# A change to a kernel

A Trainium2 kernel in raw Bass. Each change is traced through the code before it is run; then its result is given, and at the end why.

## The inputs

From the reference program:

~~~python
D_MODEL = 1024
BATCH = 1
SEQ = 512
DEPTH = 2
CHUNK = 64
N_MIXERS = 2
GLA_HEADS = 4
GLA_DK = D_MODEL // 2
GLA_DV = D_MODEL
GLA_DK_HEAD = GLA_DK // GLA_HEADS
GLA_DV_HEAD = GLA_DV // GLA_HEADS
GLA_GATE_RANK = 16
GLA_GATE_TAU = 16.0
GLA_IN_WIDTH = 2 * GLA_DK + 2 * GLA_DV + GLA_GATE_RANK
ATT_HEADS = 16
ATT_HEAD_DIM = D_MODEL // ATT_HEADS
LEFT_CHUNKS = 8
BAND = (LEFT_CHUNKS + 1) * CHUNK
MAX_REL = 128
N_REL = 2 * MAX_REL + 1
D_FF = 4 * D_MODEL
DEEPNORM_ALPHA = (2.0 * DEPTH) ** 0.25
DEEPNORM_BETA = (8.0 * DEPTH) ** -0.25
LN_EPS = 1e-5
RMS_EPS = 1e-6
NEG_INF = -1e30
N_GLA_LAYERS = (DEPTH + 1) // 2
N_ATT_LAYERS = DEPTH // 2
HGRN_HEADS = 4
HGRN_KEY = 128
HGRN_VAL = 128
HGRN_KW = HGRN_HEADS * HGRN_KEY
HGRN_VW = HGRN_HEADS * HGRN_VAL
HGRN_CHUNK = 64
POOL_WINDOWS = (2, 4, 8, 16)
POOL_GROUP = 128
POOL_WIDTH = POOL_GROUP * len(POOL_WINDOWS)
FOX_HEADS = 16
FOX_HEAD_DIM = 64
FOX_WIDTH = FOX_HEADS * FOX_HEAD_DIM
FOX_BLOCK = 128
N_ODD = DEPTH // 2
def setup_inputs(seed=0):
    out = dict(first_inputs(seed))
    for name, value in second_inputs(seed + 1).items():
        if name != "x":
            out[name + "_2"] = value
    return out
def setup_inputs(seed=0):
    import zlib
    import numpy as np
    out = dict(_drawn_inputs(seed))
    spreads = {}
    factors = {'gla_b_gk': 6.422,
     'gla_g_norm': 8.0,
     'att_b_in': 7.44,
     'att_rel_bias': 7.17,
     'norm_g_2': 2.943,
     'ada_b_2': 2.992,
     'hgrn_lb_2': 7.488,
     'hgrn_onorm_g_2': 7.82,
     'pool_scale_2': 8.0,
     'fox_qnorm_g_2': 8.0,
     'fox_knorm_g_2': 8.0}
    for name, (base, spread) in spreads.items():
        noise = np.random.default_rng([zlib.crc32(name.encode()), seed]).standard_normal(out[name].shape)
        drawn = base * np.exp(spread * noise) if base else spread * noise
        out[name] = __import__('jax').numpy.asarray(drawn.astype(out[name].dtype))
    for name, factor in factors.items():
        out[name] = (out[name] * factor).astype(out[name].dtype)
    return out
~~~

## The kernel

This version passes the check below. Parts that the changes do not touch are left out, as marked.

~~~python
from contextlib import ExitStack
import concourse.bass as bass
from concourse import mybir
F32 = mybir.dt.float32
F32R = mybir.dt.float32r
U32 = mybir.dt.uint32
ALU = mybir.AluOpType
ACT = mybir.ActivationFunctionType
AX = mybir.AxisListType.X
P = 128
SEQ = 512
D = 1024
ST = SEQ // P
KT = D // P
COLS = 512
HK = 4
FF = 4 * D
FB = FF // COLS
CH = 64
NC = SEQ // CH
DEPTH = 2
# ... lines 22 to 31 left out
RING = 4
# ... lines 33 to 40 left out
def build(nc, T, out):
    ctx = ExitStack()
    def sb(name, shape, dt=F32, where=None):
        return (where or ctx).enter_context(nc.sbuf_tensor(name, shape, dt))
    def sem(name):
        return ctx.enter_context(nc.semaphore(name))
    with ctx:
        banks = ctx.enter_context(nc.psum_tensor("bank", [P, 8, COLS], F32))
        bank = [banks[:, i, :] for i in range(8)]
# ... lines 50 to 52 left out
        xT = sb("xT", [P, 2, KT, SEQ], F32R, where=x_ctx)
# ... lines 54 to 57 left out
        u32 = sb("u32", [P, 2, SEQ])
        vrow = u32[:, :, :].rearrange("p a b -> p (a b)")[:, 0:NV * P].rearrange("p (t n) -> p t n", n=P)
        cols = sb("cols", [P, NV * P])
        ident = sb("ident", [P, P])
        ones = sb("ones", [P, P])
# ... lines 63 to 67 left out
        csil = sb("csil", [P, 16])
        ctmp = sb("ctmp", [P, 16])
        modcol = sb("modcol", [P, 48])
        scol = sb("scol", [P, KT])
        bcol = sb("bcol", [P, KT])
# ... lines 73 to 87 left out
        def col(name, k=0, n=1):
            return cols[:, ROWS[name] + k:ROWS[name] + k + n]
        base, J = {}, 0
# ... lines 91 to 103 left out
        ADA = [kview(T["w_ada"][l]) for l in range(DEPTH)]
        raw_ld = [sem("raw_ld0"), sem("raw_ld1")]
        hi_made = sem("hi_made")
        lo_made = sem("lo_made")
        lo_part = sem("lo_part")
        w_used = sem("w_used")
        dve_step = sem("dve_step")
        act_step = sem("act_step")
        const_made = sem("const_made")
        def sems(stage, *names):
            return [sem(f"{n}_{stage}") for n in names]
        shared = {n: sem(n) for n in ("tr_done", "u_made", "xT_ready")}
        TS = {}
        for n, _ in PANELS:
# ... lines 118 to 120 left out
            TS[s] = {"k0": KT * len(TS), "tok_ready": sem("tok_ready_" + s), "bank_free": sem("bank_free_" + s), **shared}
        tile_done, tile0, var_made, sd_made = sem("tile_done"), {}, sem("var_made"), sem("sd_made")
# ... lines 123 to 130 left out
        ff_ada_ld, res_done = sems("ff", *[f"ada_ld{i}" for i in range(RING)]), sem("res_done")
# ... lines 132 to 135 left out
        def sp_half(sp, j, slot, src, peel=False):
            if not peel:
                sp.wait_ge(lo_made, j - 1)
            sp.dma_start(raw[:, slot], src).then_inc(raw_ld[slot], 16)
# ... lines 140 to 145 left out
        def sp_panels(sp, name, n, extra=None):
# ... lines 147 to 155 left out
        def act_high(act, q, slot, peel=False):
            act.wait_ge(raw_ld[slot], 16 * q + 16)
            if not peel:
                act.wait_ge(w_used, 2 * q + slot - 1)
# ... lines 160 to 166 left out
        def low_ready(pe, j, k):
            if k < HK - 1:
                pe.wait_ge(lo_part, (HK - 1) * j + k + 1)
            else:
                pe.wait_ge(lo_made, j + 1)
        def first_half(pe, j, kind, free, free_at, ts, before={}):
            for k, t in WAVE:
                if (k, t) in before:
                    before[k, t]()
                if t == 0:
                    low_ready(pe, j, k)
                    pe.wait_ge(ts["bank_free"], k + 1)
                if k == 0:
                    pe.wait_ge(free, free_at + t + 1)
                mm = pe_tile(pe, bank[t][:, :], 0, k, k, t, kind, k == 0, False,
                             (ts["xT_ready"], ts["k0"] + k + 1) if t == 0 else None)
            mm.then_inc(w_used, 1)
        def pe_tile(pe, out_ap, slot, k, kk, t, kind, start, stop, low_x=None):
            for n, (a, b) in enumerate([(0, 0), (0, 1), (1, 0)]):
                if a and low_x:
                    pe.wait_ge(*low_x)
                w = wsp[:, slot, b, k, :]
                if kind == "T":
                    l, r = wsp[:, slot, b, k, t * P:t * P + P], xT[:, a, kk, :]
                else:
                    l, r = xT[:, a, kk, t * P:t * P + P], w
                mm = pe.matmul(out_ap, l, r, start=(start and n == 0), stop=(stop and n == 2))
            return mm
        def pe_panel(pe, j, bk, kind, free, free_at, ts, first, last, between=None):
            if first:
                first_half(pe, j, kind, free, free_at, ts, {(3, 2): between} if between else {})
            for t, h in LAST_FIRST if last else [(t, h) for h in range(1 if first else 0, 2) for t in range(ST)]:
                if h == 0:
                    pe.wait_ge(free, free_at + t + 1)
                for k in range(HK):
                    if t == 0:
                        low_ready(pe, j + h, k)
                        if first:
                            pe.wait_ge(ts["xT_ready"], ts["k0"] + HK + k + 1)
                    mm = pe_tile(pe, bank[bk + t][:, :], h, k, HK * h + k, t, kind, h == 0 and k == 0, h == 1 and k == HK - 1)
                if t == 3:
                    mm.then_inc(w_used, 1)
                elif h == 1:
                    mm.then_inc(tile_done, 1)
        def pe_panels(pe, name, ts, runs, between=None):
            s = TS[ts]
            i0 = 0
            for kind, pairs in runs:
                def pair(i):
                    for b in range(2):
                        pe_panel(pe, base[name] + 4 * i + 2 * b, 4 * b, kind[b], s["bank_free"], 8 * i + 4 * b, s,
                                 b == 0 and isinstance(i, int), b == 1 and kind == "NN", between)
                if pairs > 1:
                    with pe.Fori(i0, i0 + pairs) as i:
# ... lines 221 to 223 left out
                i0 += pairs
        def wait_tile(eng, name, panel, t):
            if t < 3:
                eng.wait_ge(tile_done, tile0[name] + 3 * panel + t + 1)
            else:
                eng.wait_ge(w_used, base[name] + 2 * panel + 2)
        def act_evac(act, name, ts, i, fn):
            for b in range(2):
                act_ahead(act, name, 2 * i + b, 0)
                for t in range(4):
                    if t == 3 and b == 0:
                        act_ahead(act, name, 2 * i, 1)
# ... lines 236 to 249 stand in the diff
                pe.wait_ge(s["tok_ready"], 1 + k // HK)
                if k == 0:
                    pe.wait_ge(mod_made, 4)
                elif k in (2, 3):
                    pe.wait_ge(g_sem["g"], ST + k + 1)
                for t in range(ST):
                    mm = pe.transpose(bank[k][:, t * P:t * P + P], gg[:, t, k * P:k * P + P], ident[:, :])
                mm.then_inc(s["tr_done"], 1)
        def pe_transposes_hgrn(pe, ks):
            s = TS["mid_even_out"]
            for k in ks:
                if k in (0, 3, KT - 1):
                    pe.wait_ge(s["tok_ready"], {0: 1, 3: 2, KT - 1: 3}[k])
                elif k == 2:
                    pe.wait_ge(h_sem["pc"], 4)
                at = k * P - 3 * P if 3 <= k < KT - 1 else COLS + min(k, 3) * P
                for t in range(ST):
                    mm = pe.transpose(bank[k][:, t * P:t * P + P], tok[:, t, at:at + P], ident[:, :])
                mm.then_inc(s["tr_done"], 1)
        def pe_transposes_by_tile(pe, ts, need, ahead, between=None):
# ... lines 270 to 279 left out
            for k in range(KT):
# ... lines 281 to 286 left out
                turn(k, ST - 1).then_inc(s["tr_done"], 1)
        def act_transposed(act, ts, scale, bias, at_half=None):
            s = TS[ts]
            for k in range(KT):
# ... lines 291 to 300 stand in the diff
                    act.wait_ge(s["xT_ready"], s["k0"] + k - 1)
                kw = {}
                if scale is not None:
# ... lines 304 to 311 stand in the diff
            dve.wait_ge(s["bank_free"], k + 1)
            dve.tensor_tensor(xT[:, 1, k], u32[:, k % 2], xT[:, 0, k].bitcast(F32), ALU.subtract)\
               .then_inc(s["xT_ready"], 1)
        def dve_transposed(dve, ts, at_half=None):
            for k in range(KT):
                if k == HK and at_half:
                    at_half()
                dve_split_x(dve, ts, k)
        dcount, acount = [0], [0]
        def dchain(dve, ins):
            ins.then_inc(dve_step, 1)
            dcount[0] += 1
            dve.wait_ge(dve_step, dcount[0])
        def achain(act, ins):
            ins.then_inc(act_step, 1)
            acount[0] += 1
            act.wait_ge(act_step, acount[0])
        def sp_ff(sp, l, ada, rows):
# ... lines 330 to 332 left out
            def ada_tiles(m, ks, peel=False):
                for k in ks:
                    if not (peel and k < RING):
                        sp.wait_ge(s["ada_used"], KT * m + k - RING + 1)
                    if peel and k == RING - 1:
                        sp.wait_ge(hid["xT_ready"], hid["k0"] + KT)
                    sp.dma_start(ada_slot(l, k % RING).rearrange("p (l n) -> p l n", n=w), ada[:, k, :, bass.ds(m * w, w)])\
                      .then_inc(s["ada_ld"][k % RING], 16)
# ... lines 341 to 372 left out
        def pe_ff(pe, l):
            s = FS[f"ff{l}"]
            b = base[f"ff{l}"]
            ts = TS[f"hid_ff{l}"]
            def up(m, peel=False):
# ... lines 378 to 380 left out
                for h in range(1 if peel else 0, 2):
                    for t in range(4):
                        if h == 0:
                            pe.wait_ge(s["sq_done"], 4 * m - 4 + t + 1)
                        for k in range(HK):
                            if t == 0:
                                low_ready(pe, j + h, k)
                            if peel and t == 0:
                                pe.wait_ge(ts["xT_ready"], ts["k0"] + HK * h + k + 1)
                            mm = pe_tile(pe, bank[t][:, :], h, k, HK * h + k, t, "T", h == 0 and k == 0,
                                         h == 1 and k == HK - 1)
                        if h == 1 and t < 3:
                            mm.then_inc(s["ff1_tile"], 1)
                    mm.then_inc(w_used, 1)
# ... lines 395 to 405 left out
            def down(i, peel=False):
                j = b + 4 * i + 4
                pe.wait_ge(s["hT_ready"], 4 * i + 4)
                for n in range(2):
                    for t in range(ST):
# ... lines 411 to 413 left out
                        mm.then_inc(s["ff2_tile"] if t < 3 else w_used, 1)
            def down_pair():
                i, j = FB - 2, b + 4 * FB - 4
                for q, h in enumerate((hT[l], xT)):
                    pe.wait_ge(s["hT_ready"], 4 * (i + q) + 4)
                    for t in range(ST):
# ... lines 420 to 422 left out
                        if t == ST - 1:
                            mm.then_inc(w_used, 1)
                        elif q == 1:
                            mm.then_inc(s["ff2_tile"], 1)
                pe.wait_ge(s["sq_done"], 4 * FB)
                for t in range(ST):
                    for q, h in enumerate((hT[l], xT)):
                        columns = ()
                        if t == 0:
                            if q == 0:
                                pe.wait_ge(s["ada_used"], KT * FB)
# ... lines 434 to 436 left out
                        if t == ST - 1:
                            mm.then_inc(w_used, 1)
# ... lines 439 to 448 left out
            pe.wait_ge(mod_made, (5, 8)[l])
            for r, off in enumerate(mod_rows[l]):
                pe.wait_ge(s["acc_done"], 8 * (FB - 2) + 2 * r + 2)
                pe_modrow(pe, modacc[l], off, ST + 2 * r, mod_done)
            pe.wait_ge(s["acc_done"], 8 * (FB - 2) + 2 * ST)
            if l:
                pe_modcols(pe, modacc[l], range(24, 40), HK - 1, mod_done, at=SEQ - P)
        def act_ff(act, l):
            s = FS[f"ff{l}"]
            b = base[f"ff{l}"]
            def relu(m, t, peel=False):
                if t < 3:
                    act.wait_ge(s["ff1_tile"], 3 * m + t + 1)
                else:
                    act.wait_ge(w_used, b + (2 if peel else 4 * m))
# ... lines 464 to 494 left out
        def dve_ff(dve, l, cb, layers, gate, ln_at, before_pair, affine):
# ... lines 496 to 502 left out
            def residual(t, done):
                dve.tensor_tensor(tok[:, t], tok[:, t], lnrow[l][:, 0:1], ALU.mult).then_inc(res_done, 1)
                dve.wait_ge(res_done, 2 * ST * l + done + 1)
                dve.tensor_tensor(tok[:, t], tok[:, t], lnrow[l][:, 1:2], ALU.add).then_inc(res_done, 1)
# ... lines 507 to 511 left out
            def add(i, n, peel=False):
                c = slice(n * COLS, n * COLS + COLS)
                for t in range(ST):
# ... lines 515 to 517 left out
                    else:
                        dve.wait_ge(w_used, b + 4 * i + 4 + n + 1)
                    if peel:
                        ins = dve.tensor_copy(y, bank[4 + t][:, :])
                    else:
                        dve.wait_ge(s["acc_done"], 8 * i - 8 + 4 * n + t + 1)
                        ins = dve.tensor_tensor(y, bank[4 + t][:, :], y, ALU.add)
                    ins.then_inc(s["acc_done"], 1)
# ... lines 526 to 529 left out
            def add_pair(n, t, settled=False):
                c, m = slice(n * COLS, n * COLS + COLS), ST * n + t
                z = htmp[l][:, t % 2]
                if t < 3:
                    dve.wait_ge(s["ff2_tile"], 6 * (FB - 2) + 3 * n + t + 1)
                else:
                    dve.wait_ge(w_used, b + 4 * FB - 2 + 2 * n)
                y = bank[ST - ST * n + t][:, :]
                if settled:
                    dve.tensor_tensor(z, y, gate[:, c], ALU.mult).then_inc(s["acc_done"], 1)
                    dve.wait_ge(s["acc_done"], 8 * (FB - 2) + m + 1)
                    dchain(dve, dve.tensor_tensor(tok[:, t, c], tok[:, t, c], z, ALU.add))
                else:
                    dve.tensor_tensor(z, y, x[:, t, c], ALU.add).then_inc(s["acc_done"], 1)
                    dve.wait_ge(s["acc_done"], 8 * (FB - 2) + m + 1)
                    dchain(dve, dve.tensor_tensor(z, z, gate[:, c], ALU.mult))
                    dchain(dve, dve.scalar_tensor_tensor(tok[:, t, c], tok[:, t, c], ALPHA, z, ALU.mult, ALU.add))
                dve_statistics(dve, t, n)
            def ada(m, ks):
                acc = modacc[l][:, :].rearrange("p (l n) -> p l n", l=layers)[:, :, bass.ds(m * w, w)]
# ... lines 550 to 556 stand in the diff
                ada(i + 1, range(4, 6))
                add(i, 0, peel)
                ada(i + 1, range(6, 8))
                add(i, 1, peel)
# ... lines 561 to 572 left out
            dve.sem_inc(x_new, 1)
            for i in range(ST + 1, FB - 2):
# ... lines 575 to 587 left out
        def dve_mod_tile(dve, acc, w, k, c, ld, ld_at, used, done):
            dve.wait_ge(ld, ld_at)
            if k == 0:
                ins = dve.tensor_scalar(acc, w, c, None, ALU.mult)
            else:
                dve.wait_ge(used, done)
                ins = dve.scalar_tensor_tensor(acc, w, c, acc, ALU.mult, ALU.add)
            ins.then_inc(used, 1)
        def pe_modcols(pe, acc, blocks, bk, done, wrap=6 * KT, at=0):
            for b in blocks:
                a = b % wrap * P
                mm = pe.matmul(bank[bk][:, at + b:at + b + 1], acc[:, a:a + P], ones[:, 0:1], start=True, stop=True)
            if done:
                mm.then_inc(done, 1)
# ... lines 602 to 615 left out
        def act_normalised(act, name, t, ready):
# ... lines 617 to 619 left out
            for c in halves_of_last(t):
                act.activation(tok[:, t, c], tok[:, t, c], ACT.Identity, scale=rstd[:, t:t + 1], bias=shift[:, t:t + 1]).then_inc(ready, 1)
# ... lines 622 to 655 left out
        def dve_w16_split(dve, pad, done):
            dchain(dve, dve.memset(pad[:, :, :, :].bitcast(F32), 0.0))
            dchain(dve, dve.tensor_copy(pad[:, 0, :, 0:GLA_R], w16[:, :, :]))
            dve.sem_inc(done, 1)
            dve.tensor_tensor(pad[:, 1, :, 0:GLA_R], w16[:, :, :], pad[:, 0, :, 0:GLA_R].bitcast(F32), ALU.subtract)\
               .then_inc(done, 1)
        def dve_residual(dve, l, tiles):
            for t in tiles:
                dchain(dve, dve.tensor_tensor(x[:, t], tok[:, t], lnrow[l][:, 0], ALU.mult))
                ins = dve.tensor_tensor(x[:, t], x[:, t], lnrow[l][:, 1], ALU.add)
                dchain(dve, ins)
            if t == ST - 1:
                dve.sem_inc(x_new, 1)
# ... lines 669 to 677 stand in the diff
        gk = sb("gk", [P, GLA_H, SEQ], where=g_ctx)
        gv = sb("gv", [P, ST, D], where=g_ctx)
        gg = sb("gg", [P, ST, D], where=g_ctx)
        wgk2 = sb("wgk2", [2 * GLA_R, GLA_H * GLA_DK], where=g_ctx)
        ring0 = sb("ring0", [P, RING, COLS], where=g_ctx)
        acc0 = tok[:, :, :].rearrange("p s d -> p (s d)")
# ... lines 684 to 783 left out
        cumd = nc.dram_tensor("cumd", (HEADS, SEQ), F32, kind="Internal").ap()
        x_ld, w16_ld, gk2_ld, gate_ld, ln_ld = (sem(n) for n in ("x_ld", "w16_ld", "gk2_ld", "gate_ld", "ln_ld"))
        vtr_done, cols_made, esil_done = (sem(n) for n in ("vtr_done", "cols_made", "esil_done"))
        ada0_ld = [sem(f"ada0_ld{i}") for i in range(RING)]
        ada0_used = sem("ada0_used")
        mod_done, mod_made, lohi_made, gkT_done = sem("mod_done"), sem("mod_made"), sem("lohi_made"), sem("gkT_done")
        x_new = sem("x_new")
        brow_ld = sem("brow_ld")
        normed = sem("normed")
        out_ready = sem("out_ready")
        RS = {n: {"x": sem(f"x_made_{n}")} for n in ("even_in", "odd_in")}
# ... lines 795 to 803 stand in the diff
        GLA_S, GLA_D, GLA_O, GLA_KV = 0, 2, 4, 6
        GLA_PANEL = (0, 1, 2, 4, 3, 5)
        def gla_kv(n):
# ... lines 807 to 813 left out
        def gla_pe(pe):
            s = g_sem
            free = TS["in_gla_in"]["bank_free"]
            def piece(i):
                seq, (t, h) = 2 + i // 8, PIECE[i % 8]
                if h == 0:
# ... lines 820 to 822 left out
                    elif before // 4 % 2 == 0:
# ... lines 824 to 826 left out
                for k in range(HK):
                    if t == 0:
                        low_ready(pe, base["gla_in"] + 2 * seq + h, k)
                    mm = pe_tile(pe, bank[GLA_D + t % 2][:, :], h, k, HK * h + k, t, "N", h == 0 and k == 0, h == 1 and k == HK - 1)
                if t == 3:
                    mm.then_inc(w_used, 1)
# ... lines 833 to 839 stand in the diff
                        mm = pe.matmul(bank[GLA_S][0:2 * GLA_R, :], lohi[:, k].rearrange("p b r -> p (b r)"), xT[:, a, k, :],
                                       start=(k == 0 and a == 0), stop=(k == KT - 1 and a == 1))
                mm.then_inc(gkT_done, 1)
            def gate_logits(h):
# ... lines 844 to 848 left out
            def turned(h):
# ... lines 850 to 852 left out
                for c in range(ST):
                    mm = pe.transpose(bank[GLA_S][:, c * P:c * P + P], gke[:, h % 2, c * P:c * P + P], ident[:, :])
# ... lines 855 to 863 left out
            def chunk_states(h, part):
# ... lines 865 to 872 left out
                for n in range(4 * part, min(4 * part + 4, NC - 1)):
                    pp = slice((n % 2) * CH, (n % 2) * CH + CH)
# ... lines 875 to 877 left out
            def output(h):
# ... lines 879 to 882 left out
                for c in range(ST):
                    mm = pe.matmul(gla_o(h, c), gAT[:, h % 2, c, :], gv[:, c, h * GLA_DV:h * GLA_DV + GLA_DV], start=True, stop=False,
                                   skip_group_check=True)
                    for n in (2 * c, 2 * c + 1):
                        if n == 0:
                            continue
                        r = slice((n % 2) * CH, (n % 2) * CH + CH)
# ... lines 890 to 911 stand in the diff
                    pe_piece(pe, "gla_in", "in_gla_in", 1, 4, "T", h, t, free, ST)
                if h == 0:
                    gate_logits(0)
                    gate_logits(1)
            for i in range(4 * 8):
# ... lines 917 to 920 left out
                for h, at in enumerate((2, 4, 13, 17)):
                    if i == at:
                        turned(h)
                for h, at in enumerate((3, 5, 15, 20)):
                    if i == at:
                        scores(h)
                for h, at in enumerate((8, 12, 24, 28)):
                    if i in (at, at + 1):
                        chunk_states(h, i - at)
                for h, at in enumerate((11, 18, 27, 30)):
# ... lines 931 to 941 stand in the diff
                    if b == 39:
                        mm.then_inc(mod_done, 1)
                if i == 30:
                    pe.wait_ge(ada0_used, N0)
                    pe.wait_ge(mod_made, 3)
                    pe_modrow(pe, acc0, D, GLA_S, mod_done)
        def gla_act(act):
            s = g_sem
            free = TS["in_gla_in"]["bank_free"]
            def query_key(seq, t):
                if seq == 0 and t == 3:
                    act_ahead(act, "gla_in", seq, 1)
                wait_tile(act, "gla_in", seq, t)
                act.activation((gq, gk)[seq][:, t], bank[4 * seq + t][:, :], ACT.Copy).then_inc(free, 1)
            def evac(i):
# ... lines 957 to 959 left out
                wait_tile(act, "gla_in", seq, t)
# ... lines 961 to 1021 left out
        def gla_dve(dve, modulation):
# ... lines 1023 to 1027 left out
            def gates(h):
# ... lines 1029 to 1035 left out
                dve.tensor_tensor_scan(c, greset, c, 0.0, ALU.mult, ALU.add).then_inc(s["cum"], 1)
# ... lines 1037 to 1057 left out
            def taken(h):
# ... lines 1059 to 1070 left out
                dve.sem_inc(s["at"], 1)
            def states(h, part):
                dve.wait_ge(s["kv"], 2 * h + part + 1)
# ... lines 1074 to 1107 left out
                    dve.tensor_tensor(modcol[:, 24:40], bank[GLA_S][:, 24:40], col("b_ada", 24, 16), ALU.add).then_inc(mod_made, 1)
# ... lines 1109 to 1186 left out
        def pe_slot_piece(pe, name, ts, piece, first_free):
            half, i, number, kind, _, k0, k1, last, _ = piece
# ... lines 1189 to 1202 left out
        V_BANK = (2, 3, 0, 1)
        def pe_piece(pe, name, ts, seq, bk, kind, h, t, free, free_at, order=range(ST)):
# ... lines 1205 to 1247 left out
        def pe_pairs(pe, s, name, out_name, ts, work, qr, kr, v, pr, pt, mask, o_read, columns={}):
# ... lines 1249 to 1467 left out
        def fox_act(act):
            s = f_sem
            free = TS["in_odd_in"]["bank_free"]
            def copied(seq, t):
                wait_tile(act, "odd_in", seq, t)
                src = bank[seq % 2 * 4 + t][:, :]
                dst = tok[:, t, 0:COLS] if seq == 4 else fox_tile(ST * seq + t)
                if seq == 4:
                    src = bank[V_BANK[t]][:, :]
# ... lines 1477 to 1597 left out
        def fox_bias_load(eng, p):
            src = bass.AP(cumd.tensor, 2 * p * SEQ, [[0, P], [SEQ, 2], [1, SEQ]])
# ... lines 1600 to 1792 left out
        def hgrn_dve_bounds(dve):
# ... lines 1794 to 1799 left out
            dve.sem_inc(s["lb"], 1)
# ... lines 1801 to 1806 left out
        def hgrn_dve(dve):
# ... lines 1808 to 1813 left out
            for h in range(4):
                dve.wait_ge(TS["in_even_in"]["bank_free"], KT + ST + h + 1)
                dchain(dve, dve.tensor_scalar(hf[:, h], hf[:, h], omlb[:, h:h + 1], lb[:, h:h + 1], ALU.mult, ALU.add))
                dve.tensor_scalar(hk[:, h], hf[:, h], -1.0, 1.0, ALU.mult, ALU.add).then_inc(s["f"], 1)
            for h in range(4):
                dve.wait_ge(s["logf"], h + 1)
                dve.tensor_tensor_scan(hf[:, h], hreset, hf[:, h], 0.0, ALU.mult, ALU.add).then_inc(s["cum"], 1)
# ... lines 1821 to 1859 left out
            def states(h):
# ... lines 1861 to 1868 left out
                dve.sem_inc(s["state"], 1)
# ... lines 1870 to 1882 left out
            def pool(g):
                u, w, o = hu[:, g], POOLS[g], pools[:, g % 2]
                dve.wait_ge(TS["in_even_in"]["bank_free"], KT + 3 * ST + g + 1)
# ... lines 1886 to 1921 left out
            dve.sem_inc(ready, 1)
# ... lines 1923 to 1929 left out
            dve.sem_inc(ready, 1)
            def last_head():
                written(3)
                dve.wait_ge(s["out"], 16)
                dve.sem_inc(ready, 1)
            dve_transposed(dve, "mid_even_out", last_head)
        def by_two(a):
            return a.rearrange("p (two n) -> p two n", two=2)
        block = ctx.enter_context(nc.Block())
# ... lines 1939 to 1961 stand in the diff
            for r, (gate, piece) in enumerate([(gate1, 2), (gate2, 5)]):
# ... lines 1963 to 1969 stand in the diff
                ada0_tile(g)
            g = 2
            for j in range(2, 12):
# ... lines 1973 to 1979 left out
            sp.wait_ge(TS["mid_gla_out"]["xT_ready"], TS["mid_gla_out"]["k0"] + KT)
            sp_lnrow(sp, 0, 0)
            sp_ff(sp, 0, ADA[1].unsqueeze(2), [T["b_ada"][1, i * D:i * D + D] for i in (2, 5)])
# ... lines 1983 to 1996 left out
            sp.dma_start(pw[:, :, :], T["pool_w_2"][0].rearrange("g c d -> c g d")).then_inc(h_sem["pw"], 16)
            sp_panels(sp, "even_out", 2)
            sp.wait_ge(TS["mid_even_out"]["xT_ready"], TS["mid_even_out"]["k0"] + KT)
            sp.dma_start(fbf[:, :], T["fox_b_f_2"][0].unsqueeze(1)).then_inc(f_sem["bf"], 16)
            sp.dma_start(w16[:, :, :], W["odd_in"][:, :, 4 * D:4 * D + HEADS]).then_inc(w16_ld, 16)
# ... lines 2002 to 2016 left out
        def _(pool):
            def made(ins):
                ins.then_inc(const_made, 1)
# ... lines 2020 to 2050 left out
            def low(i, slot):
                pool.wait_ge(hi_made, 2 * i + slot + 1)
                for k in range(HK):
                    ins = pool.tensor_tensor(wsp[:, slot, 1, k], raw[:, slot, k], wsp[:, slot, 0, k].bitcast(F32), ALU.subtract)
                    ins.then_inc(lo_part if k < HK - 1 else lo_made, 1)
# ... lines 2056 to 2059 left out
        scale_at = lambda k: scol[:, k:k + 1]
        bias_at = lambda k: bcol[:, k:k + 1]
        @block.scalar
        def _(act):
            act.preload_act_table_set(LN_EXP)
            act.wait_ge(vtr_done, 1)
            act.activation(cols[:, :], bank[0][:, 0:NV * P], ACT.Copy).then_inc(cols_made, 1)
            act.wait_ge(cols_made, 1)
# ... lines 2068 to 2074 stand in the diff
            act_transposed(act, "mid_gla_out", lambda k: col("gla_g_norm", k), None)
            act_out(act, "gla_out")
            act_normalised_tiles(act, "gla_out", TS["hid_ff0"]["tok_ready"], base["gla_out"] // 2 + 2)
            act_transposed(act, "hid_ff0", scale_at, bias_at, lambda: act_high(act, base["ff0"] // 2, 1))
# ... lines 2079 to 2109 left out
        @block.tensor
        def _(pe):
            pe.wait_ge(vec_ld, 16)
            pe.wait_ge(const_made, 3)
# ... lines 2114 to 2126 stand in the diff
            pe_transposes_by_tile(pe, "hid_ff0", 2, KT - 1)
            pe_ff(pe, 0)
            pe.wait_ge(const_made, NCONST)
            pe_transposes_by_tile(pe, "in_att_in", 1, HK, lambda: pe.wait_ge(mod_made, 6))
# ... lines 2131 to 2134 left out
            pe_transposes_by_tile(pe, "in_even_in", 1, HK - 1, lambda: pe.wait_ge(mod_made, 9))
# ... lines 2136 to 2141 left out
            pe_out(pe, f_sem, "odd_out")
        @block.vector
        def _(dve):
            dve.wait_ge(esil_done, 1)
# ... lines 2146 to 2173 stand in the diff
            dve.sem_inc(lohi_made, 1)
            dve.tensor_tensor(lohi[:, :, 1, :], w16[:, :, :], lohi[:, :, 0, :].bitcast(F32), ALU.subtract).then_inc(lohi_made, 1)
            def modulation(tiles):
# ... lines 2177 to 2183 stand in the diff
                for n in range(2):
                    for t in range(ST):
                        wait_tile(dve, name, n, t)
                        dve_mix(dve, t, n, bank[4 * n + t][:, :], gate)
            def next_columns(at, bk, bias, done, off=0):
                c = slice(at, at + 16)
                dve.wait_ge(mod_done, done)
                dchain(dve, dve.tensor_tensor(modcol[:, c], bank[bk][:, off + at:off + at + 16], bias, ALU.add))
            def next_rows(l, one, done):
                dve.wait_ge(brow_ld, 32 * l + 32)
                for r, gate in enumerate((gate1, gate2)):
                    dve.wait_ge(mod_done, done + r)
                    for n in range(2):
                        c = slice(n * COLS, n * COLS + COLS)
                        dchain(dve, dve.scalar_tensor_tensor(gate[:, c], bank[4 + 2 * r + n][:, :], one, brow[l][:, r, c], ALU.add, ALU.add))
                dve.sem_inc(mod_made, 1)
            def rms_fold(l):
                dchain(dve, dve.tensor_scalar(ctmp[:, 0:8], modcol[:, 24 * l + 8:24 * l + 16], 1.0, None, ALU.add))
# ... lines 2202 to 2205 left out
            dve.sem_inc(ready, 1)
# ... lines 2207 to 2211 left out
            def before_pair0():
                next_columns(0, ST, col("b_ada", 48, 16), 5)
                dve_fold(dve, 0, 1, 0, 8)
                dve.sem_inc(mod_made, 1)
# ... lines 2216 to 2224 left out
            dve.sem_inc(mod_made, 1)
# ... lines 2226 to 2228 left out
            def before_pair1():
                next_columns(0, ST, col("ada_b_2", 0, 16), 9)
                rms_fold(0)
                dve.sem_inc(mod_made, 1)
# ... lines 2233 to 2241 left out
            dve.sem_inc(x_new, 1)
# ... lines 2243 to 2245 left out
            def gated(name, gate, new, halves):
                for n in range(2):
                    for t in range(ST):
# ... lines 2249 to 2251 left out
                        ins = dve.tensor_tensor(x[:, t, c], x[:, t, c], tok[:, t, c], ALU.add)
                        if n == 1 or halves:
                            ins.then_inc(new, 1)
            gated("even_out", gate1, RS["odd_in"]["x"], False)
            dve.sem_inc(x_new, 1)
# ... lines 2257 to 2295 left out
~~~

## The check

Each version is built for the chip and then run in the instruction-level simulator with its race detector on. The run must end, and the outputs must be finite and agree with the reference within bounds. A version can fail by a data race, a semaphore race, a deadlock, NaN or inf, wrong values, a read of memory that it has not written, or a refusal by the build. The simulator fills memory that was never written with NaN and refuses most reads of bytes that still belong to an earlier tile.

## Change 1, to the kernel above

~~~diff
--- before.py
+++ after.py
@@ -236,14 +236,17 @@
                     wait_tile(act, name, 2 * i + b, t)
                     fn(b, t, bank[4 * b + t]).then_inc(TS[ts]["bank_free"], 1)
             act_ahead(act, name, 2 * i + 1, 1)
-        def pe_turn_x(pe, k):
-            for t in range(ST):
-                mm = pe.transpose(bank[k][:, t * P:t * P + P], x[:, t, k * P:k * P + P], ident[:, :])
-            mm.then_inc(TS["in_gla_in"]["tr_done"], 1)
-        def pe_second_columns(pe):
-            pe.wait_ge(ada0_used, 2 * KT)
-            pe.wait_ge(lohi_made, 1)
-            pe_modcols(pe, acc0, [b + HK for b in FIRST_COLS], KT - 1, mod_done)
+        def pe_first_x(pe, g):
+            pe.wait_ge(x_ld, 16 * g + 16)
+            for k in (2 * g, 2 * g + 1):
+                if k >= 2:
+                    pe.wait_ge(TS["in_gla_in"]["bank_free"], k - 1)
+                for t in range(ST):
+                    mm = pe.transpose(bank[X_BANK + k % 2][:, t * P:t * P + P], x[:, t, k * P:k * P + P], ident[:, :])
+                mm.then_inc(TS["in_gla_in"]["tr_done"], 1)
+        def pe_first_columns(pe, g):
+            pe.wait_ge(ada0_used, KT * (g + 1))
+            pe_modcols(pe, acc0, [2 * g, 2 * g + 1, KT + 2 * g, KT + 2 * g + 1], KT - 1, vtr_done)
         def pe_transposes_gla(pe):
             s = TS["mid_gla_out"]
             for k in range(KT):
@@ -291,10 +294,10 @@
                 if k == HK and at_half:
                     at_half()
                 act.wait_ge(s["tr_done"], s["k0"] + k + 1)
-                if ts == "in_gla_in" and k == 0:
-                    act.wait_ge(lohi_made, 1)
-                elif ts == "in_gla_in" and k == HK:
-                    act.wait_ge(mod_made, 1)
+                src = bank[k]
+                if ts == "in_gla_in":
+                    src = bank[X_BANK + k % 2]
+                    act.wait_ge(lohi_made, k // 2 + 1)
                 elif ts == "hid_ff1" and k == 0:
                     act.wait_ge(mod_made, 7)
                 if k >= 2:
@@ -304,8 +307,8 @@
                     kw["scale"] = scale(k)
                 if bias is not None:
                     kw["bias"] = bias(k)
-                act.activation(u32[:, k % 2], bank[k][:, :], ACT.Identity, **kw).then_inc(s["u_made"], 1)
-                act.activation(xT[:, 0, k], bank[k][:, :], ACT.Identity, **kw).then_inc(s["bank_free"], 1)
+                act.activation(u32[:, k % 2], src[:, :], ACT.Identity, **kw).then_inc(s["u_made"], 1)
+                act.activation(xT[:, 0, k], src[:, :], ACT.Identity, **kw).then_inc(s["bank_free"], 1)
         def dve_split_x(dve, ts, k):
             s = TS[ts]
             dve.wait_ge(s["u_made"], s["k0"] + k + 1)
@@ -550,7 +553,7 @@
                 for k in ks:
                     t = ada_slot(l, k % RING).rearrange("p (l n) -> p l n", n=w)
                     dve_mod_tile(dve, acc, t, k, csil[:, cb + k:cb + k + 1], s["ada_ld"][k % RING],
-                                 16 * (KT // RING * (FB * l + m) + k // RING + 1), s["ada_used"], KT * m + k)
+                                 16 * (4 + KT // RING * (FB * l + m) + k // RING + 1), s["ada_used"], KT * m + k)
             def step(i, peel=False):
                 ada(i + 1, range(0, 4))
                 square(i + 1)
@@ -669,9 +672,11 @@
         def sp_lnrow(sp, l, i):
             for r, n in enumerate(("ln_g", "ln_b")):
                 sp.dma_start(lnrow[l][:, r], T[n][l, i, :].partition_broadcast(P)).then_inc(ln_ld, 16)
+        GROUP = D // 4
+        X_BANK, SUM_BANK = 4, 6
         ada_ring, modacc, hT, h32, htmp, lnrow, brow = {}, {}, {}, {}, {}, {}, {}
         s_ctx = ExitStack()
-        ring_s = sb("ring_s", [P, KT, 2, COLS], where=s_ctx)
+        ring_s = sb("ring_s", [P, 2, KT, 2, GROUP], where=s_ctx)
         s_ctx.close()
         g_ctx = ExitStack()
         gq = sb("gq", [P, GLA_H, SEQ], where=g_ctx)
@@ -795,9 +800,7 @@
         st_out = sem("st_out")
         g_sem = {n: sem("gla_" + n) for n in ("gkT", "pre", "la", "softplus", "cum", "exps", "dl", "edl", "qk", "ke", "a",
                                               "keT", "keTs", "at", "kv", "state", "o", "ss", "out", "sg", "g")}
-        N0 = 10 * KT
-        FIRST_LOADS = ((0, 1, 2), (3, 4), (5, 6), (7,))
-        FIRST_COLS = (0, 1, 2, 3, 8, 9, 10, 11)
+        N0 = 12 * KT
         mod_rows = [(2 * D, 5 * D), (2 * D, 5 * D)]
         NCONST = 11 + max(POOLS) + 3 * len(LEVELS)
         PIECE = ((0, 0), (1, 0), (0, 1), (1, 1), (2, 0), (3, 0), (2, 1), (3, 1))
@@ -833,7 +836,7 @@
                 elif h == 1:
                     mm.then_inc(tile_done, 1)
             def low_rank():
-                pe.wait_ge(lohi_made, 3)
+                pe.wait_ge(lohi_made, 6)
                 pe.wait_ge(free, KT + 1)
                 for k in range(KT):
                     for a in range(2):
@@ -890,22 +893,20 @@
                         mm = pe.matmul(gla_o(h, c)[r, :], gq[:, h, n * CH:n * CH + CH], gst[:, n, :], start=False,
                                        stop=True, skip_group_check=True)
                 mm.then_inc(s["o"], 1)
-            def second_x():
-                pe.wait_ge(x_ld, 32)
-                for k in range(HK, KT - 2):
-                    pe_turn_x(pe, k)
             ts = TS["in_gla_in"]
-            first_half(pe, base["gla_in"], "T", free, 0, ts,
-                       {(1, 0): second_x, (2, 0): lambda: pe_turn_x(pe, KT - 2), (3, 1): lambda: pe_second_columns(pe)})
-            pe.wait_ge(mod_made, 1)
-            pe_turn_x(pe, KT - 1)
-            for k in range(HK):
-                low_ready(pe, base["gla_in"] + 1, k)
-                pe.wait_ge(ts["xT_ready"], ts["k0"] + HK + k + 1)
+            for k in range(KT):
+                low_ready(pe, base["gla_in"] + k // HK, k % HK)
+                pe.wait_ge(free, k + 1)
                 for t in range(ST):
-                    mm = pe_tile(pe, bank[t][:, :], 1, k, HK + k, t, "T", False, k == HK - 1)
-                    if k == HK - 1:
-                        mm.then_inc(tile_done if t < ST - 1 else w_used, 1)
+                    mm = pe_tile(pe, bank[t][:, :], k // HK, k % HK, k, t, "T", k == 0, k == KT - 1,
+                                 (ts["xT_ready"], ts["k0"] + k + 1) if t == 0 else None)
+                    if k == KT - 1 and t < ST - 1:
+                        mm.then_inc(tile_done, 1)
+                if k % HK == HK - 1:
+                    mm.then_inc(w_used, 1)
+                if k % 2 == 0 and k < KT - 2:
+                    pe_first_x(pe, k // 2 + 1)
+                    pe_first_columns(pe, k // 2 + 1)
             low_rank()
             for h in range(2):
                 for t in range(ST):
@@ -931,11 +932,11 @@
                     if i == at:
                         output(h)
                 if i == 22:
-                    pe.wait_ge(ada0_used, 4 * KT)
+                    pe.wait_ge(ada0_used, 6 * KT)
                     pe.wait_ge(s["at"], GLA_H)
                     pe_modrow(pe, acc0, 2 * D, GLA_S, mod_done)
                 if i == 23:
-                    pe.wait_ge(ada0_used, 8 * KT)
+                    pe.wait_ge(ada0_used, 10 * KT)
                     pe.wait_ge(mod_made, 2)
                 for b in COLUMNS_AT.get(i, ()):
                     mm = pe.matmul(bank[GLA_S][:, b:b + 1], acc0[:, b % (ST * KT) * P:b % (ST * KT) * P + P], ones[:, 0:1], start=True, stop=True)
@@ -1939,23 +1940,30 @@
         @block.sync
         def _(sp):
             sp.dma_start(vrow[:, :, :], T["vec_rows"].rearrange("(t p) n -> p t n", p=P)).then_inc(vec_ld, 16)
-            def x_columns(part):
-                c = slice(part * COLS, part * COLS + COLS)
+            def x_columns(g):
+                if g:
+                    sp.wait_ge(x_ld, 16 * g)
+                c = slice(g * GROUP, g * GROUP + GROUP)
                 sp.dma_start(x[:, :, c], T["x"][0].rearrange("(s p) d -> p s d", p=P)[:, :, c]).then_inc(x_ld, 16)
             def first_weights(part):
                 sp_half(sp, part, part, W["gla_in"][:, HK * part:HK * part + HK, 0:COLS], peel=True)
-            for part in range(2):
-                for i, ks in enumerate(FIRST_LOADS):
-                    if part:
-                        sp.wait_ge(ada0_used, ks[-1] + 1)
-                    for k in ks:
-                        sp.dma_start(ring_s[:, k], by_two(ADA[0][:, k, 0:2 * D])[:, :, part * COLS:part * COLS + COLS])\
-                          .then_inc(ada0_ld[i], 16)
-                    if i == 0:
-                        if part:
-                            sp.wait_ge(x_ld, 16)
-                        x_columns(part)
-                first_weights(part)
+            def first_tiles(g, pairs):
+                for i in pairs:
+                    if g >= 2:
+                        sp.wait_ge(ada0_used, KT * (g - 2) + 2 * i + 2)
+                    for k in (2 * i, 2 * i + 1):
+                        sp.dma_start(ring_s[:, g % 2, k], by_two(ADA[0][:, k, 0:2 * D])[:, :, g * GROUP:g * GROUP + GROUP])\
+                          .then_inc((ada0_ld, ff_ada_ld)[g % 2][i], 16)
+            first_tiles(0, range(2))
+            x_columns(0)
+            first_weights(0)
+            first_tiles(0, range(2, HK))
+            first_tiles(1, range(HK))
+            x_columns(1)
+            first_weights(1)
+            for g in range(2, HK):
+                first_tiles(g, range(HK))
+                x_columns(g)
             sp.dma_start(w16[:, :, :], W["gla_in"][:, :, 6 * COLS:6 * COLS + GLA_R]).then_inc(w16_ld, 16)
             for b in range(2):
                 sp.dma_start(wgk2[b * GLA_R:b * GLA_R + GLA_R, :], T["gla_w_gk2"][0]).then_inc(gk2_ld, 16)
@@ -1963,7 +1971,7 @@
                 sp.dma_start(gate[:, :], T["b_ada"][0, piece * D:piece * D + D].partition_broadcast(P)).then_inc(gate_ld, 16)
             w = W["gla_in"]
             def ada0_tile(g):
-                sp.wait_ge(ada0_used, 2 * KT + g - RING + 1)
+                sp.wait_ge(ada0_used, 4 * KT + g - RING + 1)
                 at = 2 * D + g // KT * COLS
                 sp.dma_start(ring0[:, g % RING], ADA[0][:, g % KT, at:at + COLS]).then_inc(ada0_ld[g % RING], 16)
             for g in range(2):
@@ -2068,7 +2076,6 @@
             act.activation(ctmp[:, :], col("c", 0, 16), ACT.Exp, scale=-1.0).then_inc(esil_done, 1)
             act_high(act, 0, 0, peel=True)
             def second_weights():
-                act.wait_ge(ada0_used, 2 * KT - 1)
                 act_high(act, 0, 1, peel=True)
             act_transposed(act, "in_gla_in", scale_at, bias_at, second_weights)
             gla_act(act)
@@ -2114,13 +2121,9 @@
             for t in range(NV):
                 mm = pe.transpose(bank[0][:, t * P:t * P + P], vrow[:, t, :], ident[:, :])
             mm.then_inc(vtr_done, 1)
-            pe.wait_ge(x_ld, 16)
             pe.wait_ge(cols_made, 1)
-            pe.wait_ge(ada0_used, 4)
-            for k in range(HK):
-                pe_turn_x(pe, k)
-            pe.wait_ge(ada0_used, KT)
-            pe_modcols(pe, acc0, FIRST_COLS, KT - 1, vtr_done)
+            pe_first_x(pe, 0)
+            pe_first_columns(pe, 0)
             gla_pe(pe)
             pe_transposes_gla(pe)
             pe_panels(pe, "gla_out", "mid_gla_out", [("NN", 1)])
@@ -2146,28 +2149,33 @@
             dchain(dve, dve.tensor_scalar(ctmp[:, :], ctmp[:, :], 1.0, None, ALU.add))
             dchain(dve, dve.reciprocal(ctmp[:, :], ctmp[:, :]))
             dchain(dve, dve.tensor_tensor(csil[:, :], ctmp[:, :], col("c", 0, 16), ALU.mult))
-            def first_tile(g):
-                part, k = g // KT, g % KT
-                i = [k in ks for ks in FIRST_LOADS].index(True)
-                dve_mod_tile(dve, by_two(acc0[:, 0:2 * D])[:, :, part * COLS:part * COLS + COLS], ring_s[:, k], k,
-                             csil[:, k:k + 1], ada0_ld[i], 16 * (part + 1) * len(FIRST_LOADS[i]), ada0_used, g)
-            def first_sums(part, sem, n, made):
-                dve.wait_ge(sem, n)
-                sums, c = bank[KT - 1], HK * part
-                dchain(dve, dve.tensor_tensor(bcol[:, c:c + HK], sums[:, c:c + HK], col("b_ada", c, HK), ALU.add))
-                dchain(dve, dve.tensor_tensor(ctmp[:, 0:HK], sums[:, KT + c:KT + c + HK], col("b_ada", KT + c, HK), ALU.add))
-                dchain(dve, dve.tensor_tensor(scol[:, c:c + HK], ctmp[:, 0:HK], ones[:, c:c + HK], ALU.add))
-                dve.sem_inc(made, 1)
-            for g in range(KT):
-                first_tile(g)
-            first_sums(0, vtr_done, 2, lohi_made)
-            for k in range(HK):
-                first_tile(KT + k)
-                dve_split_x(dve, "in_gla_in", k)
-            for g in range(KT + HK, 2 * KT):
-                first_tile(g)
-            first_sums(1, mod_done, 1, mod_made)
-            for k in range(HK, KT):
+            def first_tile(g, k):
+                acc = by_two(acc0[:, 0:2 * D])[:, :, g * GROUP:g * GROUP + GROUP]
+                sums, w, c = by_two(bank[SUM_BANK][:, :]), ring_s[:, g % 2, k], csil[:, k:k + 1]
+                dve.wait_ge((ada0_ld, ff_ada_ld)[g % 2][k // 2], 32 * (g // 2) + 32)
+                if k == 0:
+                    ins = dve.tensor_scalar(sums, w, c, None, ALU.mult)
+                else:
+                    dve.wait_ge(ada0_used, KT * g + k)
+                    ins = dve.scalar_tensor_tensor(sums if k < KT - 1 else acc, w, c, sums, ALU.mult, ALU.add)
+                ins.then_inc(ada0_used, 1)
+            def first_sums(g):
+                dve.wait_ge(vtr_done, g + 2)
+                sums, c = bank[KT - 1], 2 * g
+                dchain(dve, dve.tensor_tensor(bcol[:, c:c + 2], sums[:, c:c + 2], col("b_ada", c, 2), ALU.add))
+                dchain(dve, dve.tensor_tensor(ctmp[:, 0:2], sums[:, KT + c:KT + c + 2], col("b_ada", KT + c, 2), ALU.add))
+                dchain(dve, dve.tensor_tensor(scol[:, c:c + 2], ctmp[:, 0:2], ones[:, c:c + 2], ALU.add))
+                dve.sem_inc(lohi_made, 1)
+            for g in range(HK):
+                for k in range(KT):
+                    first_tile(g, k)
+                    if g and k == 2:
+                        dve_split_x(dve, "in_gla_in", 2 * g - 2)
+                    elif g and k == 4:
+                        dve_split_x(dve, "in_gla_in", 2 * g - 1)
+                first_sums(g)
+            dve.sem_inc(mod_made, 1)
+            for k in range(KT - 2, KT):
                 dve_split_x(dve, "in_gla_in", k)
             dve.wait_ge(w16_ld, 16)
             dchain(dve, dve.tensor_copy(lohi[:, :, 0, :], w16[:, :, :]))
@@ -2177,7 +2185,7 @@
                 for g in tiles:
                     at = (2 * D + g // KT * COLS) % (ST * D)
                     dve_mod_tile(dve, acc0[:, at:at + COLS], ring0[:, g % RING], g % KT, csil[:, g % KT:g % KT + 1], ada0_ld[g % RING],
-                                 16 * (2 * len(FIRST_LOADS[g % RING]) + g // RING + 1), ada0_used, 2 * KT + g)
+                                 16 * (4 + g // RING + 1), ada0_used, 4 * KT + g)
             gla_dve(dve, modulation)
             dve_transposed(dve, "mid_gla_out")
             def y_and_statistics(name, gate):
~~~

### Trace

1. The hunks in order.
- `pe_turn_x` and `pe_second_columns` go. `pe_first_x` (banks 4 and 5) and `pe_first_columns` (bank 7, signal `vtr_done`) come in.
- `act_transposed` reads `X_BANK + k % 2` for `in_gla_in` and waits on `lohi_made` at `k // 2 + 1`.
- The `dve_ff` `ada` wait gains a base of 4 loads.
- `ring_s` is reshaped to [P, 2, 8, 2, 256]; `GROUP`, `X_BANK` and `SUM_BANK` are new.
- `N0` goes from 80 to 96; the `FIRST_*` tuples go.
- `low_rank` waits on `lohi_made` 6 instead of 3.
- The query panel becomes a k loop over banks 0 to 3, with transposes and columns between.
- The waits at i = 22 and i = 23 become `ada0_used` 48 and 80.
- SP loads four column groups, on `ada0_ld` for even groups and `ff_ada_ld` for odd ones.
- `ada0_tile` moves to base 32. ACT loses one `ada0_used` wait. The PE prologue is shortened.
- DVE sums in bank 6; `first_sums` waits on `vtr_done`, increments `lohi_made` per group, then `mod_made` once.
- `modulation` uses bases 4 and 32.

2. Load semaphores. Can a wait be met by the wrong DMA? In group 0, sem i gets tiles 2i and 2i+1, 32 in all, and DVE waits for `32 * (g // 2) + 32` = 32. Group 2 reuses that semaphore and slot only after `sp.wait_ge(ada0_used, KT * (g - 2) + 2 * i + 2)`: for i = 0 that is 2, and DVE passed its 32 wait before those increments. Group 3 waits for 8 + 2i + 2, and its sum reaches 64. Both sets therefore end at 64 = 16 * 4, which matches the base 4 in `modulation` and in `dve_ff`. `x_columns(g)` waits for 16g before the next x load, so its counts are unambiguous as well. Closed.

3. `ring_s` space: 2 * 8 * 2 * 256 * 4 = 32,768 bytes, and the old 8 * 2 * 512 * 4 is the same. It overlays `gq`, `gk` and `gv` (8 + 8 + 16 KiB). ACT writes `gq` only after the query tile is done. That needs `bank_free` 8, hence `lohi_made` 4, hence `ada0_used` 32, when every tile has been read. Closed.

4. Bank 6. `sums` is [P, 2, 256] fp32, which is 512 columns, one bank. `scalar_tensor_tensor(sums ..., w, c, sums, ...)` takes one tensor from PSUM and a 4-byte output, legal by the Trainium skill's PSUM page. Each step after k = 0 waits for `ada0_used` at KT * g + k. At the group turn, `first_sums` waits on `vtr_done`, which PE signals after `ada0_used` reaches KT * (g + 1), so k = 7 has finished reading before k = 0 overwrites. PE writes the key panel into banks 4 to 7 only after its 32 wait. Closed.

5. Banks 4 and 5. For k = 2, `pe_first_x(1)` waits `bank_free` 1, the second ACT read of k = 0; for k = 7 it waits 6, the release of k = 5. ACT reads k after `tr_done` k + 1. Bank 7: columns g + 1 follow `ada0_used` 8(g + 2), which DVE reaches only after `first_sums(g)` and its chained waits. Closed.

6. Does the new interleave lock up? PE at k = 0 needs `bank_free` 1 and `xT_ready` 1. ACT k = 0 needs `lohi_made` 1, from `first_sums(0)` at `vtr_done` 2 (one from the vec transposes, one from columns 0). DVE splits 0 at g = 1, k = 2 and 1 at k = 4. PE then runs `pe_first_x(1)` (`bank_free` 1 and 2) and columns 1 (`ada0_used` 16), giving `vtr_done` 3, `lohi_made` 2, and ACT k = 2 proceeds. At k = 4, PE issues group 3 after splits from g = 3, and `vtr_done` reaches 5. At k = 6 and 7 DVE splits after `first_sums(3)`. No cycle. The `ada0_used` totals: 32 + 64 = 96 = `N0`, and 48 and 80 are the old 32 and 64 plus 16. `lohi_made` reaches 4 + 2 = 6 for `low_rank`. Closed.

7. Removed signals. The old `pe_second_columns` ended with `pe_modcols(..., KT - 1, mod_done)`, and old `first_sums(1, mod_done, 1, mod_made)` took that first increment. The new `pe_first_columns` signals `vtr_done` for all four groups, while `dve.sem_inc(mod_made, 1)` is kept. So `mod_made` keeps its numbering and `mod_done` loses one. Do the later `mod_done` waits allow for that?

8. Old `mod_done` count: second columns 1, `pe_modrow` at i = 22 gives 2, the b == 39 column gives 3, `pe_modrow` at i = 30 gives 4. One increment per `pe_modrow` fits `next_rows`, which waits `done + r` for two gates. The `ff0` columns give 5, and `before_pair0` calls `next_columns(0, ST, col("b_ada", 48, 16), 5)`, whose wait is `dve.wait_ge(mod_done, done)`. That fits exactly, and the diff leaves it at 5. It also parallels `mod_made`: 1 for the first sums, then PE's waits at 2, 3 and 4, then 5.

9. New count: i = 22 gives 1, b == 39 gives 2, i = 30 gives 3, the `ff0` columns give 4. Can PE go on to a fifth? In `pe_ff` the next row product stands behind `pe.wait_ge(mod_made, (5, 8)[l])`, that is 5 for l = 0. The fifth `mod_made` is the `dve.sem_inc(mod_made, 1)` in `before_pair0`, after the wait for `mod_done` 5. DVE waits for PE and PE for DVE.

10. It may stop sooner. At i = 23 PE waits for `mod_made` 2, whose DVE side lies in the left-out lines of `gla_dve`. Those lines are untouched, so a wait there numbered 2 for the first gate row would hold with `mod_done` at 1. The exact number is not printed. Hidden increments in `ff0` are unchanged too; slack there would need the old count to exceed 5 before `mod_made` 5, which the consecutive numbering speaks against.

11. Remaining places: the dropped ACT wait on `ada0_used` guarded no data that `act_high` reads, since that call waits on `raw_ld`. Column slices match: group g covers 256g and 1024 + 256g, blocks 2g, 2g+1, 8+2g, 8+2g+1.

12. Forecast: races and values on the new front end close. The lost `mod_done` increment is met on every schedule, at the first gate row in GLA or at the latest before the `ff0` pair, and the engines then wait for ever. A hang is expected.

Verdict before the run: it deadlocks (chance of passing: 5 in 100).

### Result

The version deadlocked.

~~~text
DeadlockException: Deadlock detected!
simulate(): machine quiescent with 36 timeline(s) still parked — deadlock:
  core 0 I-1156: parked on SemWait { wait: SyncWait { sync_type: semaphore, id: 129, ant_name: Some("tile_done"), wait_mode: sem_ge_imm, wait_value: Some(16), wait_reg: None }, receive_overhead_ns: 8 }
  core 0 I-11817: parked on SemWait { wait: SyncWait { sync_type: semaphore, id: 166, ant_name: Some("mod_done"), wait_mode: sem_ge_imm, wait_value: Some(2), wait_reg: None }, receive_overhead_ns: 7 }
[cut]
~~~

## Trying a fix

Steps 7 to 10 found it. I-1156 waits for `tile_done` 16 and I-11817 for `mod_done` 2, likely step 10's first gate-row wait, with only one increment made; the rest is cut. A repair can restore the first `mod_done` increment, keeping all later numbers.

~~~diff
--- before.py
+++ after.py
@@ -247,5 +247,5 @@
         def pe_first_columns(pe, g):
             pe.wait_ge(ada0_used, KT * (g + 1))
-            pe_modcols(pe, acc0, [2 * g, 2 * g + 1, KT + 2 * g, KT + 2 * g + 1], KT - 1, vtr_done)
+            pe_modcols(pe, acc0, [2 * g, 2 * g + 1, KT + 2 * g, KT + 2 * g + 1], KT - 1, vtr_done if g < HK - 1 else mod_done)
         def pe_transposes_gla(pe):
             s = TS["mid_gla_out"]
@@ -2161,5 +2161,5 @@
                 ins.then_inc(ada0_used, 1)
             def first_sums(g):
-                dve.wait_ge(vtr_done, g + 2)
+                dve.wait_ge(*((vtr_done, g + 2) if g < HK - 1 else (mod_done, 1)))
                 sums, c = bank[KT - 1], 2 * g
                 dchain(dve, dve.tensor_tensor(bcol[:, c:c + 2], sums[:, c:c + 2], col("b_ada", c, 2), ALU.add))
~~~

The last column group now gives `mod_done` 1, and `first_sums(3)` waits for it, so the first gate row gives 2 and the `ff0` columns give 5 again. `vtr_done` ends at 4 with no wait above that. The next `mod_done` increment follows `ada0_used` 48, which DVE reaches only after its wait for 1, so the semaphore does not race. The remaining risk is a second fault in later code that the hang kept from running, such as the `ff_ada_ld` base. Chance of passing: 85 in 100.

The patched version passed the check.

The pass confirms that one missing `mod_done` increment caused the hang and that the later counts fit again; the patched version was not run on a chip. The patch cures the fault and gives up no overlap. That I-11817 is the first gate-row wait, and that the `ff0` columns give 5, rests on left-out lines. A `dve.sem_inc(mod_done, 1)` beside the one for `mod_made` is another place, untested.

## Why change 1 failed

The rule is from the code: the waits are absolute counts, and each needs all its increments. Before the change, `pe_second_columns` supplied the first `mod_done` increment and so kept every later number reachable. A chip would hang too; the Trainium skill's page on hangs names an unsatisfiable set of semaphore waits as a cause.

The trace in hindsight. Step 7 decided it, by asking whether the later `mod_done` waits allow for one increment less. Step 10 named the likely stop, `mod_made` 2 at i = 23 with `mod_done` at 1, and the parked wait for 2 fits it. Step 9's later meeting before the `ff0` pair was not reached in the failing run. Steps 8 and 10 rested in part on left-out lines: the `ff0` columns giving the fifth increment, and the DVE wait in `gla_dve`. The other counts, 96, 48, 80, 6 and 64, recompute correctly. The patched version keeps the interleave, the bank 6 sums and the load counts that steps 2 to 6 closed, and its pass agrees with them.

To carry over. When a change removes an increment from a counted semaphore, or moves it to another one, recount every later absolute wait on the semaphore that lost it, to the first one that can no longer be met.
